# A change to a kernel

A Trainium2 kernel in raw Bass. Each change is traced through the code before it is run; then its result is given, and at the end why.

## The inputs

From the reference program:

~~~python
D_MODEL = 1024
BATCH = 1
SEQ = 512
DEPTH = 1
N_META = 16
BLOCK_Q = 128
A_HEADS = 8
A_HEAD_DIM = 64
A_WIDTH = A_HEADS * A_HEAD_DIM
IDX_HEADS = 8
IDX_DIM = 64
TOPK_MAX = 256
B_HEADS = 8
B_NOPE = 64
B_ROPE = 32
B_V = 64
B_WIDTH = B_HEADS * B_V
Q_LORA = 256
KV_LORA = 128
ROPE_THETA = 10000.0
REL_BUCKETS = 32
REL_MAX_DIST = 128
D_MIX = A_WIDTH + B_WIDTH
IN_SPLITS = (
    A_WIDTH,
    A_WIDTH,
    A_WIDTH,
    A_WIDTH,
    IDX_HEADS * IDX_DIM,
    IDX_DIM,
    IDX_HEADS,
    Q_LORA,
    KV_LORA,
    B_ROPE,
    B_WIDTH,
)
D_IN = sum(IN_SPLITS)
IN_OFFSETS = tuple(int(v) for v in np.cumsum(IN_SPLITS)[:-1])
ALPHA = (2.0 * DEPTH) ** 0.25
BETA = (8.0 * DEPTH) ** -0.25
LN_EPS = 1e-5
RMS_EPS = 1e-6
NEG = float(np.finfo(np.float32).min)
kernel_name = "hymba_dsa_mla_deepnorm"
_drawn_inputs = setup_inputs
def setup_inputs(seed: int = 0) -> dict:
    key = jax.random.key(seed)
    ks = jax.random.split(key, 16)
    f32 = jnp.float32
    nrm = lambda k, shape: jax.random.normal(k, shape, dtype=f32)
    return {
        "x": nrm(ks[0], (BATCH, SEQ, D_MODEL)),
        "meta_tokens": nrm(ks[1], (N_META, D_MODEL)),
        "ln_emb_g": 1.0 + 0.02 * nrm(ks[2], (D_MODEL,)),
        "ln_emb_b": 0.02 * nrm(ks[3], (D_MODEL,)),
        "w_in": nrm(ks[4], (DEPTH, D_MODEL, D_IN)) * D_MODEL ** -0.5,
        "w_uq": nrm(ks[5], (DEPTH, Q_LORA, B_HEADS * (B_NOPE + B_ROPE))) * Q_LORA ** -0.5,
        "q_norm_g": 1.0 + 0.02 * nrm(ks[6], (DEPTH, Q_LORA)),
        "w_ukv": nrm(ks[7], (DEPTH, KV_LORA, B_HEADS * (B_NOPE + B_V))) * KV_LORA ** -0.5,
        "kv_norm_g": 1.0 + 0.02 * nrm(ks[8], (DEPTH, KV_LORA)),
        "rel_bias": 0.2 * nrm(ks[9], (REL_BUCKETS, A_HEADS)),
        "w_out": nrm(ks[10], (DEPTH, D_MIX, D_MODEL)) * (D_MIX ** -0.5) * BETA,
        "ln_post_g": 1.0 + 0.02 * nrm(ks[11], (DEPTH, D_MODEL)),
        "ln_post_b": 0.02 * nrm(ks[12], (DEPTH, D_MODEL)),
    }
def setup_inputs(seed=0):
    import zlib
    import numpy as np
    out = dict(_drawn_inputs(seed))
    spreads = {}
    factors = {'ln_emb_g': 2.732,
     'ln_emb_b': 2.824,
     'q_norm_g': 8.0,
     'kv_norm_g': 8.0,
     'rel_bias': 8.0,
     'ln_post_g': 2.829,
     'ln_post_b': 2.887}
    for name, (base, spread) in spreads.items():
        noise = np.random.default_rng([zlib.crc32(name.encode()), seed]).standard_normal(out[name].shape)
        drawn = base * np.exp(spread * noise) if base else spread * noise
        out[name] = __import__('jax').numpy.asarray(drawn.astype(out[name].dtype))
    for name, factor in factors.items():
        out[name] = (out[name] * factor).astype(out[name].dtype)
    return out
~~~

## The kernel

This version passes the check below. Parts that the changes do not touch are left out, as marked.

~~~python
import math
from contextlib import ExitStack
import concourse.bass as bass
import concourse.mybir as mybir
import numpy as np
F32 = mybir.dt.float32
F32R = mybir.dt.float32r
BF16 = mybir.dt.bfloat16
ALU = mybir.AluOpType
ACT = mybir.ActivationFunctionType
AX_X = mybir.AxisListType.X
P = 128
D = 1024
DC = D // P
META = 16
NQ = 512
T = META + NQ
QT = NQ // P
TILES = [(4, META), (0, P), (1, P), (2, P), (3, P)]
HEADS = 8
HD = 64
PAIRS = HEADS // 2
ROPE = 32
QL = 256
KVL = 128
TOPK = 128
PICKED = TOPK - META
ROUNDS = PICKED // 8
SWAP = [*range(16, 32), *range(16)]
BUCKETS = 32
ALPHA = 2.0 ** 0.25
LN_EPS = 1e-5
RMS_EPS = 1e-6
SCALE_A = HD ** -0.5
SCALE_B = (HD + ROPE) ** -0.5
SCALE_W = HEADS ** -0.5
MASKED = float(2.0 ** 100)
FUTURE = -1e38
TAKEN = -3.4e38
QA, KA, VA, GA, QI, KI, WI, CQ, CKV, KPE, GB = 0, 512, 1024, 1536, 2048, 2560, 2624, 2632, 2888, 3016, 3048
CHUNKS = [(128 * j, min(128, T - 128 * j)) for j in range(5)]
NK = [META + 128 * (i + 1) for i in range(QT)]
POFF = [0, 144, 416, 816]
PW = 1344
SOFF = [800, 0, 1024, 272]
UNITS = [[3, 1, 0], [2]]
CO = [0, 512, 912, 1184, 1328]
IOFF = [896, 1024, 512, 0]
IW = 1280
VECW = 656
RING = 4
RAW = 3
BLOCKS = [("cq", 0), ("cq", 1), ("ckv", 0), ("kk", 0), ("qi", 0), ("qi", 1), ("gate", 0), ("gate", 1), ("qi", 2),
# ... lines 54 to 58 left out
EXTRA = [("out", 4), ("out", 5)]
NB = {b: n for n, b in enumerate(BLOCKS)}
UPQ = [(("uv", 0), 4), (("uqk", 2), 0), (("uqk", 2), 2), (("uqk", 2), 4)]
UPK = [(("uv", 0), 6), (("uv", 0), 7), (("uqk", 2), 6), (("uqk", 2), 7)]
SLOT, PREV = [], []
_pos, _owner = 0, {}
for _b in BLOCKS:
    if _b in EXTRA:
        SLOT.append(RING + EXTRA.index(_b))
        PREV.append(None)
        continue
    SLOT.append(_pos % RING)
# ... lines 71 to 73 left out
LOW_BY_DVE = [b in (("out", 0), ("out", 2), ("out", 4)) for b in BLOCKS]
HIGH_BY_DVE = [b in (("cq", 0), ("cq", 1)) for b in BLOCKS]
def last_reader(b):
    kind, n = BLOCKS[b]
    return {"ckv": ("ckv", 0, 1), "kk": ("kk", 0, 1),
            "uqpe": ("qpe", 1, 0), "uv": ("kn", 1, 1), "uqk": ("kn", 3, 1), "va": ("va", n // 2, 4),
            "ka": ("ka", n, 1), "out": ("out", n, 3)}.get(kind, (kind, n, 0))
def schedule():
    order, loaded = [], [0]
    def need(block, extra=0):
        while loaded[0] < len(BLOCKS) and (loaded[0] <= NB[block] or extra):
            prev = PREV[loaded[0]]
            if (prev is not None and ("J",) + last_reader(prev) not in order
                    or BLOCKS[loaded[0]] in EXTRA and ("S", 2 * HEADS - 1) not in order):
                assert loaded[0] > NB[block], (block, BLOCKS[prev])
                break
            extra -= loaded[0] > NB[block]
            order.append(("W", loaded[0]))
            loaded[0] += 1
    def job(kind, n=0, m=0, extra=1):
        block = {"cq": ("cq", 1), "ckv": ("ckv", 0), "kk": ("kk", 0), "qpe": ("uqpe", 0), "uv": ("uv", 0),
                 "qn": UPQ[n % PAIRS][0], "kn": UPK[n % PAIRS][0], "va": ("va", 2 * n + 1)}.get(kind, (kind, n))
        need(block)
        order.append(("J", kind, n, m))
        need(block, extra)
# ... lines 99 to 117 left out
    halves = [(r, half) for r in range(ROUNDS) for half in range(2)]
    def pick(count):
        for _ in range(min(count, len(halves))):
            order.append(("TOPK", *halves.pop(0)))
# ... lines 122 to 229 left out
ORDER = schedule()
JOBS = [s[1:] for s in ORDER if s[0] == "J"]
NJ = {j: n for n, j in enumerate(JOBS)}
TAIL = min(n for n, j in enumerate(JOBS) if j[0] == "out" and j[1] >= 4)
FRONT = range(NJ["uv", 0, 0], NJ["va", 0, 0] + 1)
def bank_of(j):
    if j in FRONT:
        n = (0, 2, 3, 1)[(j - FRONT[0]) % 4]
        return n if n >= 2 else (FRONT[0] + n) % 2
    if j >= TAIL:
        n = (j - TAIL) % 4
        return n if n >= 2 else (TAIL + n) % 2
    return j % 2
BANK = [bank_of(j) for j in range(len(JOBS))]
PRIOR = [max([i for i in range(j) if BANK[i] == BANK[j]], default=None) for j in range(len(JOBS))]
EMPTY = {"cq": (1, 0), "ckv": (1, 0), "kk": (4, 2), "qi": (1, 1), "gate": (1, 0), "qpe": (0, 2), "uv": (1, 0),
         "qn": (1, 1), "kn": (1, 1), "va": (1, 0), "qa": (2, 2), "ka": (4, 4), "out": (0, 1), "tq": (2, 0)}
BY_ACT, BY_DVE = [0], [0]
# ... lines 248 to 250 left out
BLOCK_OF = {"cq": lambda n, m: [("cq", 0), ("cq", 1)], "ckv": lambda n, m: [("ckv", 0)],
            "kk": lambda n, m: [("kk", 0)], "qpe": lambda n, m: [("uqpe", 0)], "uv": lambda n, m: [("uv", 0)],
            "qn": lambda n, m: [UPQ[n][0]], "kn": lambda n, m: [UPK[n][0]],
            "va": lambda n, m: [("va", 2 * n), ("va", 2 * n + 1)]}
MIXED = [s[1] for s in ORDER if s[0] == "MIX"]
LAST_JOB = [NJ[last_reader(_b)] for _b in range(len(BLOCKS))]
LAST_IN_JOB = max(n for n, j in enumerate(JOBS) if j[0] not in ("out", "tq"))
DROP_ROUNDS = (P - PICKED) // 8
TOPK_HALF = [lambda r: (3,), lambda r: (0, 1, 2) if r < DROP_ROUNDS else (1, 2)]
def topk_count(r, half):
    return 2 * sum(len(TOPK_HALF[half](n)) for n in range(r))
def build(nc, x, meta, ln_emb_g, ln_emb_b, rel_bias, ln_post_g, ln_post_b, weights, gains, onehot, cos_t,
          sin_t, out):
    vec_dram = nc.dram_tensor("bias_vector", (HEADS, VECW), F32, kind="Internal").ap()
    bias_dram = nc.dram_tensor("bias_by_distance", (HEADS, P, VECW), F32, kind="Internal").ap()
    ctx = ExitStack()
    with ctx:
        def sb(name, shape, dt=F32, into=None):
            return (into or ctx).enter_context(nc.sbuf_tensor(name, shape, dt))
        def sem(name):
            return ctx.enter_context(nc.semaphore(name))
        res = sb("res", [P, QT, D])
        hh = sb("hh", [P, DC, T], F32R)
        hl = sb("hl", [P, DC, T], F32R)
        raw = sb("raw", [P, RAW, DC, P])
        wh = sb("wh", [P, DC, RING * P], F32R)
        wl = sb("wl", [P, DC, RING * P], F32R)
        pr = sb("pr", [P, 2, PW])
        pt = sb("pt", [P, 2, PW])
        mix = sb("mix", [P, DC, NQ])
        with ExitStack() as first:
            v_b = sb("v_b", [P, 5, HEADS * HD], into=first)
            iw = sb("iw", [P, IW], into=first)
            tmp = sb("tmp", [P, 2, NQ], into=first)
        mbh = sb("mbh", [P, 4, NQ], F32R)
        mbl = sb("mbl", [P, 4, NQ], F32R)
        pad_m = sb("pad_m", [P, 768])
        qs = sb("qs", [P, 2, 2, NQ], F32R)
        mask = sb("mask", [P, PW], BF16)
        ident = sb("ident", [P, P])
        identb = sb("identb", [P, P], BF16)
# ... lines 292 to 298 left out
        rstd = sb("rstd", [P, 5])
        nmr = sb("nmr", [P, 5])
        ones = sb("ones", [P, P])
        mn = sb("mn", [P, 2, 4])
        den = sb("den", [P, 2, 4])
        rden = sb("rden", [P, 2, 4])
        gain = sb("gain", [P, 2 * DC + 3])
        gcol, bcol = gain[:, 0:DC], gain[:, DC:2 * DC]
        rb = sb("rb", [BUCKETS, HEADS])
        wit = sb("wit", [HEADS, NQ])
        eps_ln = sb("eps_ln", [P, 1])
        eps_rms = sb("eps_rms", [P, 1])
        with ExitStack() as latent:
            k_b = sb("k_b", [96, 2, T], into=latent)
            q_b = sb("q_b", [96, 2, NQ], into=latent)
            cqh = sb("cqh", [P, 2, NQ], F32R, latent)
            cql = sb("cql", [P, 2, NQ], F32R, latent)
            ckh = sb("ckh", [P, T], F32R, latent)
            ckl = sb("ckl", [P, T], F32R, latent)
            qpe = sb("qpe", [P, 2, NQ], into=latent)
            cos_sb = sb("cos_sb", [P, T], into=latent)
# ... lines 320 to 324 left out
        bias = sb("bias", [P, 4, T], into=sparse)
        bm = sb("bm", [P, 2, PW], into=sparse)
        ks = sb("ks", [P, 2, 2, T], F32R, sparse)
        pad = sb("pad", [P, 576], into=sparse)
# ... lines 329 to 342 left out
        ps_s = ctx.enter_context(nc.psum_tensor("ps_s", [P, 1536], F32))
        ps_t = ctx.enter_context(nc.psum_tensor("ps_t", [P, 1024], F32))
        ps_o = ctx.enter_context(nc.psum_tensor("ps_o", [P, 512], F32))
        ps_j = ctx.enter_context(nc.psum_tensor("ps_j", [P, 2, 512], F32))
# ... lines 347 to 362 left out
        w_high_dve = sem("w_high_dve")
        scaled = sem("scaled")
        res_done = sem("res_done")
        zeroed = sem("zeroed")
# ... lines 367 to 370 left out
        h_aff = sem("h_aff")
        h_aff_act = sem("h_aff_act")
        h_high = sem("h_high")
        h_high_act = sem("h_high_act")
        shift = sem("shift")
        ln_pool = sem("ln_pool")
        y_pool = sem("y_pool")
        h_low = sem("h_low")
        meta_s = sem("meta_s")
        vec_mm = sem("vec_mm")
        vec_cp = sem("vec_cp")
        job_mm = sem("job_mm")
        job_act = sem("job_act")
        job_dve = sem("job_dve")
        rope_t = sem("rope_t")
        ss_mm = sem("ss_mm")
        rms_r = sem("rms_r")
        normed = sem("normed")
        low_act = sem("low_act")
        low_dve = sem("low_dve")
        wi_mm = sem("wi_mm")
        wi_cp = sem("wi_cp")
# ... lines 393 to 401 left out
        r_done = sem("r_done")
# ... lines 403 to 418 left out
        def hbank(c):
            return (ps_s[:, 512:1024], ps_o[:, :], ps_t[:, 512:1024], ps_s[:, 1024:1536])[c % 4]
        def ibank(h, u):
            w = (512, 512, 256)[u]
            if h % 2 == 0:
                return ps_s[:, 512 * u:512 * u + w]
            return ps_o[:, 0:w] if u == 2 else ps_t[:, 512 * u:512 * u + w]
        def job_bank(j):
            if BANK[j] >= 2:
                return ps_t[:, 512 * BANK[j] - 1024:512 * BANK[j] - 512]
            return ps_j[:, BANK[j], :]
        def vec_bank(n):
            return (ps_s[0:HEADS, 0:512], ps_t[0:HEADS, P:P + VECW - 512])[n]
        def mixed(low_, c):
            if c < 4:
                return (hl if low_ else hh)[:, c, 0:NQ]
            return (mbl if low_ else mbh)[:, c - 4, :]
        def cells(buf, b):
            kind = BLOCKS[b][0]
            rows = 4 if kind == "uqpe" else DC
            cols = {"kk": HD + ROPE + HEADS}.get(kind, P)
            return buf[:, 0:rows, 0:cols]
        def raw_of(b):
            return cells(raw[:, b % RAW, :, :], b)
        def ring_of(high, b):
            buf, slot = (wh if high else wl), SLOT[b]
            if slot >= RING:
                buf, slot = (wxh if high else wxl), slot - RING
            return cells(buf[:, :, slot * P:slot * P + P], b)
        def low_made(eng, b):
            eng.wait_ge(w_low, max(LOW_BY_DVE[:b + 1].count(False), 2))
            if any(LOW_BY_DVE[:b + 1]):
                eng.wait_ge(w_low_dve, LOW_BY_DVE[:b + 1].count(True))
        def slot_free(eng, b):
            if PREV[b] is not None:
                eng.wait_ge(job_mm, LAST_JOB[PREV[b]] + 1)
            if SLOT[b] >= RING:
                eng.wait_ge(s_min, 8 * HEADS)
        def high_made(eng, b):
            if HIGH_BY_DVE[b]:
                eng.wait_ge(w_high_dve, HIGH_BY_DVE[:b + 1].count(True))
            else:
                eng.wait_ge(w_high, HIGH_BY_DVE[:b + 1].count(False))
        def low_part(eng, b, done):
            high_made(eng, b)
            slot_free(eng, b)
            eng.tensor_tensor(ring_of(False, b), raw_of(b), ring_of(True, b).bitcast(F32),
                              ALU.subtract).then_inc(done, 1)
        def high_part(act, b):
            act.wait_ge(raw_in[b % RAW], 16 * (b // RAW + 1))
            slot_free(act, b)
            act.activation(ring_of(True, b), raw_of(b), ACT.Copy).then_inc(w_high, 1)
        def q_free(act, kind, n):
            if kind == "qi" and n >= 2:
                act.wait_ge(i_mm, 3 * (n - 1))
            if kind == "qa":
                act.wait_ge(i_mm, 3 * PAIRS)
                if n >= 2:
                    act.wait_ge(s_mm, 2 * (HEADS + 2 * n - 2))
        def k_free(act, n):
            if n:
                act.wait_ge(s_mm, 2 * (HEADS + 2 * n))
            else:
                act.wait_ge(s_mm, 2 * HEADS)
                act.wait_ge(job_mm, NJ["kn", PAIRS - 1, 1] + 1)
                act.wait_ge(rope_t, 2)
                act.wait_ge(low_dve, 3)
                act.wait_ge(kp, 5)
                act.wait_ge(qpe_in, 32 * PAIRS)
# ... lines 488 to 518 left out
        def _(pool):
# ... lines 520 to 523 left out
            for buf, value in ((identb[:, :], 0.0), (causal[:, :], 0.0), (ci[:, :], 0.0), (ones[:, :], 1.0),
                               (mask[:, :], 0.0)):
                pool.memset(buf, value).then_inc(made, 1)
            pool.wait_ge(made, 7)
            pool.affine_select(out=identb[:, :], in_=identb[:, :], compare_op=ALU.not_equal, fill=1.0, base=0,
# ... lines 529 to 533 left out
            for stage, *arg in ORDER:
# ... lines 535 to 566 left out
                elif stage == "ZERO":
                    pool.wait_ge(res_done, 2 * QT)
                    for k in range(2):
                        for j in range(1, 5):
                            pool.memset(pt[:, k, CO[j]:CO[j] + META], 0.0).then_inc(zeroed, 1)
                elif stage == "R":
                    g = arg[0]
                    k = g % 2
                    for n, i in enumerate(UNITS[0] + UNITS[1]):
                        a = pr[:, k, POFF[i]:POFF[i] + NK[i]]
                        if n in (0, 3):
                            pool.wait_ge(r_done, 2 * g + (1 if n == 0 else 2))
                        pool.tensor_scalar(a, a, rden[:, k, n:n + 1], 1.0, ALU.mult, ALU.mult).then_inc(scaled, 1)
                elif stage == "FOLD":
                    h = arg[0]
                    pool.wait_ge(bias_in[h], 16)
                    if h == 0:
                        pool.wait_ge(masked, QT + 1)
                    if h >= 2:
                        pool.wait_ge(s_min, 4 * (HEADS + h - 1))
                    for i in range(QT):
                        s = slice(POFF[i], POFF[i] + NK[i])
                        pool.tensor_tensor(bm[:, h % 2, s], bias[:, h % 4, T - NK[i]:T], mask[:, s],
# ... lines 590 to 605 left out
        def _(act):
            def spread_bias(h):
                src = bass.AP(bias_dram.tensor, h * P * VECW, [[VECW - 1, P], [1, T]])
                if h >= 4:
                    act.wait_ge(folded, QT * (h - 3))
                act.dma_start(bias[:, h % 4, :], src).then_inc(bias_in[h], 16)
            for n in range(6):
                if n < 5:
# ... lines 614 to 623 left out
            for c in range(DC):
# ... lines 625 to 629 left out
                else:
                    act.wait_ge(h_aff, c // 2 + 1)
                act.activation(hh[:, c, META:T], hbank(c), ACT.Copy).then_inc(h_high, 1)
                if c == 3:
                    high_part(act, 2)
            for stage, *arg in ORDER:
# ... lines 636 to 638 left out
                elif stage == "J":
# ... lines 640 to 661 left out
                        q_free(act, kind, n)
                        for e in range(2):
                            act.activation(qs[0:HD, n % 2, e, :], bank[HD * e:HD * e + HD, :], ACT.Copy,
                                           scale=-SCALE_A).then_inc(job_act, 1)
                    elif kind == "gate":
                        if n == 0:
                            act.wait_ge(vec_out, 16)
                        act.activation(mix[:, n, :], bank, ACT.Silu).then_inc(job_act, 1)
                    elif kind == "uv":
                        r = CHUNKS[m][1]
                        act.activation(v_b[0:r, m, :], bank[0:r, :], ACT.Copy).then_inc(job_act, 1)
                    elif kind == "qn":
                        if n:
                            act.wait_ge(s_mm, 4 * n)
                        act.activation(q_b[0:HD, 0, :], bank[0:HD, :], ACT.Copy, scale=-SCALE_B).then_inc(job_act, 1)
                    elif kind == "kn":
                        if n:
                            act.wait_ge(s_mm, 4 * n)
                        act.activation(k_b[0:HD, 0, 264 * m:264 * m + 264], bank[0:HD, 0:264],
                                       ACT.Copy).then_inc(job_act, 1)
                    elif kind == "va":
                        r = CHUNKS[m][1]
                        if n == 0 and m == 0:
                            act.wait_ge(i_mm, 3 * PAIRS)
                            act.wait_ge(i_add, 4)
                        act.activation(v_a[0:r, m, 256 * n:256 * n + 256], bank[0:r, 0:256],
                                       ACT.Copy).then_inc(job_act, 1)
                    elif kind == "tq":
                        k = n % 2
                        act.activation(pt[:, k, CO[2] + META:CO[2] + META + 256], bank[:, 0:256],
                                       ACT.Copy).then_inc(job_act, 1)
                        act.activation(pt[:, k, CO[3] + META:CO[3] + META + P], bank[:, 256:384],
                                       ACT.Copy).then_inc(job_act, 1)
                    elif kind == "ka":
# ... lines 696 to 708 left out
                elif stage == "BIAS":
# ... lines 710 to 712 left out
                    act.wait_ge(rope_t, 2)
                    act.wait_ge(low_dve, 3)
                    act.wait_ge(kp, 5)
                    act.wait_ge(qpe_in, 32 * PAIRS)
# ... lines 717 to 737 left out
                elif stage == "CAST":
                    act.wait_ge(normed, 3)
                    act.activation(ckh[:, :], ckv_t, ACT.Copy).then_inc(low_act, 1)
                elif stage == "WI":
                    act.wait_ge(wi_mm, 1)
# ... lines 743 to 769 left out
                elif stage == "TP":
# ... lines 771 to 773 left out
                    if g >= 2:
                        act.wait_ge(o_mm, g // 2)
                    act.activation(pt[:, k, 0:512], ps_t[:, 0:512], ACT.Copy).then_inc(t_act, 1)
                elif stage == "MIX":
                    c = arg[0]
# ... lines 779 to 798 left out
        def _(dve):
# ... lines 800 to 802 left out
            for n in range(6):
                if n < 5:
                    t, r = TILES[n]
                    src = x_meta if t == 4 else res[:, t, :]
                    dve.wait_ge(x_in[t], 16)
                    dve.bn_stats(st[0:r, t, 0, :], src[0:r, 0:512]).then_inc(bn_s, 1)
                    dve.bn_stats(st[0:r, t, 1, :], src[0:r, 512:1024]).then_inc(bn_s, 1)
                if n:
                    u, q = TILES[n - 1]
# ... lines 812 to 820 left out
            mt = iw[:, 1024:1024 + P].rearrange("p (c n) -> p c n", c=DC)
            pm = ps_t[:, 0:P].rearrange("p (c n) -> p c n", c=DC)
            dve.wait_ge(par_in, 32)
            dve.wait_ge(x_t, 1)
# ... lines 825 to 827 left out
            dve.wait_ge(meta_s, 2)
            dve.tensor_copy(hh[:, :, 0:META], mt).then_inc(meta_s, 1)
            dve.wait_ge(meta_s, 3)
            dve.tensor_tensor(hl[:, :, 0:META], mt, hh[:, :, 0:META].bitcast(F32), ALU.subtract).then_inc(meta_s, 1)
            for n in range(2):
                dve.wait_ge(raw_in[n], 16)
                dve.tensor_copy(ring_of(True, n), raw_of(n)).then_inc(w_high_dve, 1)
            for n in range(DC + 1):
                if n < DC and n % 2 == 0:
                    dve.wait_ge(x_t, n + 2)
                    dve.tensor_scalar(hbank(n), hbank(n), gcol[:, n:n + 1], bcol[:, n:n + 1], ALU.mult,
                                      ALU.add).then_inc(h_aff, 1)
                if n:
                    c = n - 1
                    dve.wait_ge(h_high, c + 1)
                    dve.tensor_tensor(hl[:, c, META:T], hbank(c), hh[:, c, META:T].bitcast(F32),
                                      ALU.subtract).then_inc(h_low, 1)
            for stage, *arg in ORDER:
                if stage == "W":
                    if LOW_BY_DVE[arg[0]]:
                        low_part(dve, arg[0], w_low_dve)
                elif stage == "J":
                    kind, n, m = arg
                    j = NJ[kind, n, m]
                    bank = job_bank(j)
                    if EMPTY[kind][1]:
                        dve.wait_ge(job_mm, j + 1)
# ... lines 855 to 893 left out
                    elif kind == "qn":
                        if n:
                            dve.wait_ge(s_mm, 4 * n)
                        dve.tensor_scalar(q_b[0:HD, 1, :], bank[HD:P, :], -SCALE_B, None, ALU.mult).then_inc(job_dve, 1)
                    elif kind == "kn":
                        if n:
# ... lines 900 to 923 left out
                elif stage == "FLIP":
                    dve.wait_ge(i_add, 4 * HEADS)
                    dve.tensor_scalar(drop_back, iw[:, IOFF[0]:IOFF[0] + P], -1.0, None, ALU.mult).then_inc(flipped, 1)
                elif stage == "NORM":
                    n = arg[0]
# ... lines 929 to 931 left out
                    for x, c in ((cq_t[:, 0, :], 0), (cq_t[:, 1, :], 1)) if n == 0 else ((ckv_t, 2),):
                        dve.scalar_tensor_tensor(out=x, in0=x, scalar=gain[:, 2 * DC + c:2 * DC + c + 1], in1=(rq, rkv)[n],
                                                 op0=ALU.mult, op1=ALU.mult).then_inc(normed, 1)
                elif stage == "CAST":
                    for x, high, low_, c in (((cq_t[:, 0, :], cqh[:, 0, :], cql[:, 0, :], 0),
                                              (cq_t[:, 1, :], cqh[:, 1, :], cql[:, 1, :], 1)) if arg[0] == 0
                                             else ((ckv_t, ckh[:, :], ckl[:, :], 2),)):
                        dve.wait_ge(low_act, c + 1)
                        dve.tensor_tensor(low_, x, high.bitcast(F32), ALU.subtract).then_inc(low_dve, 1)
                elif stage == "I":
                    h = arg[0]
                    if h == 0:
                        dve.wait_ge(wi_cp, 1)
                        dve.wait_ge(made, 10)
                        dve.wait_ge(vec_mm, 2)
                    for n, (i, u) in enumerate([(3, 0), (2, 1), (0, 1), (1, 2)]):
                        s = slice(IOFF[i], IOFF[i] + P * (i + 1))
                        a = IOFF[i] - 512 * u
                        dve.wait_ge(i_relu, 3 * h + u + 1)
# ... lines 951 to 955 left out
                elif stage == "TOPK":
                    r, half = arg
                    tiles, done = TOPK_HALF[half](r), topk[half]
                    if r == 0:
                        dve.wait_ge(i_add, 4 * HEADS)
                        dve.wait_ge(flipped, 1)
                    for n, i in enumerate(tiles):
                        a = iw[:, IOFF[i]:IOFF[i] + P * (i + 1)] if i else drop[:, :]
                        if r:
# ... lines 965 to 981 left out
                elif stage == "S":
# ... lines 983 to 991 left out
                    for u, tiles in enumerate(UNITS):
                        dve.wait_ge(s_mm, 2 * g + u + 1)
                        for i in tiles:
                            src = ps_s[:, SOFF[i]:SOFF[i] + NK[i]]
                            if g < HEADS:
                                last = dve.tensor_reduce(mn[:, k, n:n + 1], src, AX_X, ALU.min)
                            else:
                                last = dve.tensor_tensor_reduce(pr[:, k, POFF[i]:POFF[i] + NK[i]], src,
                                                                bm[:, k, POFF[i]:POFF[i] + NK[i]], 1.0, 3e38,
                                                                ALU.add, ALU.min, mn[:, k, n:n + 1])
                            last.then_inc(s_min, 1)
                            n += 1
                elif stage == "R":
                    g = arg[0]
                    k = g % 2
                    if g >= 2:
                        dve.wait_ge(scaled, 4 * (g - 1))
                    for u, (a, b) in enumerate([(0, 3), (3, 4)]):
                        dve.wait_ge(e_done, 4 * g + b)
                        dve.reciprocal(rden[:, k, a:b], den[:, k, a:b]).then_inc(r_done, 1)
                elif stage == "TP":
                    g = arg[0]
                    k = g % 2
                    if g == 0:
                        dve.wait_ge(zeroed, 8)
                    if g >= 2:
                        dve.wait_ge(o_mm, g // 2)
                    dve.wait_ge(t_mm, 2 * g + 2)
                    dve.tensor_copy(pt[:, k, CO[1] + META:CO[1] + META + 384], ps_t[:, 512:896])
                    sm = ps_t[0:META, 896:1024].rearrange("p (i c) -> p i c", i=QT)[:, :, META:2 * META]
                    for i in range(QT):
                        last = dve.tensor_copy(pt[0:META, k, CO[i + 1]:CO[i + 1] + META], sm[:, i, :])
                    last.then_inc(t_dve, 1)
                elif stage == "PV" and arg[1]:
                    c = (arg[0] + PAIRS) % DC
                    dve.wait_ge(o_mm, arg[0] + 1)
                    dve.wait_ge(job_act, BY_ACT[NJ["gate", c, 0] + 1])
                    dve.tensor_tensor(mix[:, c, :], ps_o[:, :], mix[:, c, :], ALU.mult).then_inc(o_mix, 1)
                elif stage == "MIXL" or stage == "MIX" and arg[0] < 4:
                    c = arg[0]
                    dve.wait_ge(mix_h, MIXED.index(c) + 1)
                    if c >= 4:
                        dve.wait_ge(masked, QT + 1)
                        dve.wait_ge(rope_t, 2)
                    dve.tensor_tensor(mixed(True, c), mix[:, c, :], mixed(False, c).bitcast(F32),
                                      ALU.subtract).then_inc(mix_l, 1)
                elif stage == "LNA":
# ... lines 1039 to 1089 left out
        def _(pe):
# ... lines 1091 to 1098 left out
            for n, (a, b) in enumerate([(0, 512), (512, VECW)]):
                if n:
                    pe.wait_ge(meta_s, 1)
                pe.matmul(vec_bank(n), rb[:, :], oh_sb[:, a:b], start=True, stop=True).then_inc(vec_mm, 1)
            pe.wait_ge(xn_done, 5)
            def spread(c):
                for t in range(QT):
                    last = pe.transpose(hbank(c)[:, t * P:(t + 1) * P], res[:, t, c * P:(c + 1) * P], ident[:, :])
                last.then_inc(x_t, 1)
# ... lines 1108 to 1110 left out
            pe.wait_ge(meta_s, 4)
            def passes(dst, weights, states, rows, flip=False, ready=None, part=(True, True)):
                (wa, wb), (ha, hb) = weights, states
                n, count = 0, 3 * len(rows)
                for r in rows:
                    if ready:
                        ready(r)
                    for w, h in ((wa, ha), (wa, hb), (wb, ha)):
                        a, b = (h(r), w(r)) if flip else (w(r), h(r))
                        last = pe.matmul(dst, a, b, start=n == 0 and part[0], stop=n == count - 1 and part[1])
                        n += 1
                return last
            def both(high, low_, f):
                return (lambda r: f(high, r)), (lambda r: f(low_, r))
            def output_part(n, m, start, end):
                high, low_, s = wh, wl, SLOT[NB["out", n]] * P
                if s >= RING * P:
                    high, low_, s = wxh, wxl, s - RING * P
                base = 4 if n < 4 else 0
                def ready(i):
                    pe.wait_ge(mix_h, MIXED.index(base + i) + 1)
                    pe.wait_ge(mix_l, MIXED.index(base + i) + 1)
                dst = job_bank(NJ["out", n, m])[:, 0:256].rearrange("p (a n) -> p a n", a=2)
                return passes(dst, both(high, low_, lambda x, i: x[:, 2 * i:2 * i + 2, s:s + P]),
                              both(False, True, lambda x, i: mixed(x, base + i)[:, m * P:m * P + P]), range(start, end),
                              flip=True, ready=ready if n in (0, 4, 5) and m == 0 else None, part=(start == 0, end == 4))
            def bank_free(j):
                if PRIOR[j] is None and BANK[j] >= 2:
                    pe.wait_ge(i_add, 4 * HEADS)
                elif BANK[j] >= 2 and j >= TAIL > PRIOR[j]:
                    pe.wait_ge(t_act, 2 * HEADS)
                    pe.wait_ge(t_dve, 2 * HEADS)
                elif PRIOR[j] is not None:
                    pe.wait_ge(job_act, BY_ACT[PRIOR[j] + 1])
                    if BY_DVE[PRIOR[j] + 1]:
                        pe.wait_ge(job_dve, BY_DVE[PRIOR[j] + 1])
            for stage, *arg in ORDER:
# ... lines 1148 to 1154 left out
                elif stage == "J":
# ... lines 1156 to 1167 left out
                    if kind == "cq":
                        if n == 0:
                            high_made(pe, b)
                            for c in range(DC - 1):
                                pe.wait_ge(h_high, c + 1)
                                for k in range(2):
                                    pe.matmul(ps_j[:, k, :], wh[:, c, k * P:k * P + P], hh[:, c, META:T], start=c == 0,
# ... lines 1175 to 1177 left out
                                for k in range(2):
                                    pe.matmul(ps_j[:, k, :], wl[:, c, k * P:k * P + P], hh[:, c, META:T], start=False,
                                              stop=False)
                                pe.wait_ge(h_low, c + 1)
                                for k in range(2):
                                    pe.matmul(ps_j[:, k, :], wh[:, c, k * P:k * P + P], hl[:, c, META:T],
                                              start=False, stop=False)
                                if c < 4:
                                    spread(c + 4)
                            pe.wait_ge(h_high, DC)
                            pe.wait_ge(h_low, DC)
                            for k in range(2):
                                for w, x in ((wh, hh), (wl, hh), (wh, hl)):
                                    last = pe.matmul(ps_j[:, k, :], w[:, DC - 1, k * P:k * P + P], x[:, DC - 1, META:T],
                                                     start=False, stop=x is hl)
                                last.then_inc(job_mm, 1)
                        continue
                    high_made(pe, b)
                    low_made(pe, b)
                    bank_free(j)
                    s = SLOT[first] * P
                    if kind in ("va", "out"):
                        w = 256
                        if kind == "out":
                            early = n in (4, 5) and m == 0
                            last = output_part(n, m, 3 if early else 0, 4)
                        else:
                            t0, r = CHUNKS[m]
                            last = passes(bank[0:r, 0:w], both(wh, wl, lambda x, c: x[:, c, s:s + w]),
                                          both(hh, hl, lambda x, c: x[:, c, t0:t0 + r]), range(DC), flip=True)
                    elif kind in ("qi", "qa", "gate"):
                        last = passes(bank, both(wh, wl, lambda x, c: x[:, c, s:s + P]),
                                      both(hh, hl, lambda x, c: x[:, c, META:T]), range(DC))
                    elif kind in ("ckv", "kk", "ka"):
                        r = HD + ROPE + HEADS if kind == "kk" else P
                        last = passes(bank[0:r, 0:264], both(wh, wl, lambda x, c: x[:, c, s:s + r]),
                                      both(hh, hl, lambda x, c: x[:, c, 264 * m:264 * m + 264]), range(DC))
                    elif kind in ("qpe", "qn"):
                        if kind == "qpe" and n == 0:
                            pe.wait_ge(low_act, 2)
                            pe.wait_ge(low_dve, 2)
                        row = 2 * n if kind == "qpe" else UPQ[n][1]
                        last = passes(bank, both(wh, wl, lambda x, c: x[:, row + c, s:s + P]),
                                      both(cqh, cql, lambda x, c: x[:, c, :]), range(2))
                    elif kind == "kn":
                        last = passes(bank[:, 0:264], both(wh, wl, lambda x, c: x[:, UPK[n][1], s:s + P]),
                                      both(ckh, ckl, lambda x, c: x[:, 264 * m:264 * m + 264]), range(1))
                    elif kind == "uv":
                        t0, r = CHUNKS[m]
                        if m == 0:
                            pe.wait_ge(low_act, 3)
                            pe.wait_ge(low_dve, 3)
                        last = passes(bank[0:r, :].rearrange("p (a n) -> p a n", a=4),
                                      both(wh, wl, lambda x, c: x[:, 0:4, s:s + P]),
                                      both(ckh, ckl, lambda x, c: x[:, t0:t0 + r]), range(1), flip=True)
                    last.then_inc(job_mm, 1)
                elif stage == "SS":
                    pe.wait_ge(made, 6)
                    if arg[0] == 0:
                        pe.wait_ge(vec_cp, 2)
                        pe.wait_ge(squared, 2)
                        for c in range(2):
                            last = pe.matmul(ps_s[:, 0:NQ], ones[:, :], cq_sq[:, c, :], start=c == 0, stop=c == 1)
                    else:
                        pe.wait_ge(squared, 4)
                        for m in range(2):
                            last = pe.matmul(ps_s[:, 512 + 512 * m:776 + 512 * m], ones[:, :],
                                             ckv_sq[:, 264 * m:264 * m + 264], start=True, stop=True)
                    last.then_inc(ss_mm, 1)
                elif stage == "WI":
# ... lines 1248 to 1277 left out
                elif stage == "S":
# ... lines 1279 to 1292 left out
                    for u, tiles in enumerate(UNITS):
# ... lines 1294 to 1299 left out
                        for i in tiles:
                            for a, b in ([(0, 240), (240, 528)] if i == 3 else [(0, NK[i])]):
                                dst = ps_s[:, SOFF[i] + a:SOFF[i] + b]
                                if g < HEADS:
                                    pe.matmul(dst, q_b[:, e, i * P:(i + 1) * P], k_b[:, e, a:b], start=i >= 2,
                                              stop=b <= NK[i] - 144, skip_group_check=True)
                                else:
                                    for v in range(2):
                                        last = pe.matmul(dst, qs[:, p % 2, e, i * P:(i + 1) * P], ks[:, e, v, a:b],
                                                         start=v == 0, stop=v == 1)
                        if g < HEADS:
                            for i in tiles:
                                a = SOFF[i] + NK[i] - 144
                                last = pe.matmul(ps_s[:, a:a + 144], identb[:, :], causal[:, :], start=False, stop=True,
                                                 skip_group_check=True)
                        last.then_inc(s_mm, 1)
                elif stage == "TP":
                    g = arg[0]
                    src = pr[:, g % 2, :]
                    pe.wait_ge(scaled, 4 * g + 4)
                    if g:
                        pe.wait_ge(t_act, g)
                    else:
                        pe.wait_ge(job_act, BY_ACT[FRONT[-1] + 1])
                        pe.wait_ge(job_dve, BY_DVE[FRONT[-1] + 1])
                    for i in range(QT):
                        last = pe.transpose(ps_t[:, i * P:(i + 1) * P], src[:, POFF[i]:POFF[i] + P], ident[:, :])
                    last.then_inc(t_mm, 1)
                    if g:
                        pe.wait_ge(t_dve, g)
                    for i in range(1, QT):
                        pe.transpose(ps_t[:, 512 + (i - 1) * P:512 + i * P], src[:, POFF[i] + P:POFF[i] + 2 * P],
                                     ident[:, :])
                    for i in range(QT):
                        a = POFF[i] + P * (i + 1)
                        last = pe.transpose(ps_t[0:META, 896 + 32 * i:928 + 32 * i], src[96:P, a:a + META],
                                            ident[96:P, 96:P])
                    last.then_inc(t_mm, 1)
                elif stage == "PV":
                    n, part = arg
                    v = v_b if n < PAIRS else v_a
                    if part == 0:
                        if n == 0:
                            pe.wait_ge(wi_cp, 1)
                            pe.wait_ge(job_act, BY_ACT[NJ["uv", 0, 4] + 1])
                        else:
                            pe.wait_ge(o_mix, n)
                        if n == PAIRS:
                            pe.wait_ge(job_act, BY_ACT[NJ["va", 1, 4] + 1])
                        pe.wait_ge(t_act, 2 * n + 2)
                        pe.wait_ge(job_act, BY_ACT[NJ["tq", 2 * n + 1, 0] + 1])
                        pe.wait_ge(t_dve, 2 * n + 2)
                    for j, (t0, r) in list(enumerate(CHUNKS))[1 if part else 0:None if part else 1]:
                        q0 = max(0, P * j - META)
                        for e in range(2):
                            c = HD * (2 * (n % PAIRS) + e)
                            last = pe.matmul(ps_o[HD * e:HD * e + HD, q0:NQ], v[0:r, j, c:c + HD],
                                             pt[0:r, e, CO[j]:CO[j] + NQ - q0], start=j == 0, stop=j == 4)
                    if part:
                        last.then_inc(o_mm, 1)
def weight_blocks(w_in, w_uq, w_ukv, w_out):
    got = np.zeros((len(BLOCKS), P, DC, P), np.float32)
# ... lines 1362 to 1364 left out
    wukv = w_ukv[0].reshape(P, HEADS, 2 * HD)
    for b, (kind, n) in enumerate(BLOCKS):
        if kind == "kk":
            got[b, :, :, 0:HD] = win[:, :, KI:KI + HD]
# ... lines 1369 to 1389 left out
def tables():
    half = BUCKETS // 2
    k = np.arange(VECW)
    dist = np.maximum(np.where(k <= T, NK[-1] - P - k, NK[-1] - P + VECW - k), 0)
    far = half + (np.log(np.maximum(dist, 1).astype(np.float32) / np.float32(half))
                  / np.float32(math.log(128 / half)) * np.float32(BUCKETS - half)).astype(np.int32)
    bucket = np.where(dist < half, dist, np.minimum(far, BUCKETS - 1))
    onehot = (np.arange(BUCKETS)[:, None] == bucket[None, :]).astype(np.float32)
    freq = np.float32(10000.0) ** (-np.arange(0, ROPE, 2, dtype=np.float32) / np.float32(ROPE))
    ang = np.arange(T, dtype=np.float32)[None, :] * freq.astype(np.float32)[:, None]
    cos, sin = np.cos(ang), np.sin(ang)
    return onehot, np.tile(np.concatenate([cos, cos]), (4, 1)), np.tile(np.concatenate([-sin, sin]), (4, 1))
NAMES = ["x", "meta_tokens", "ln_emb_g", "ln_emb_b", "rel_bias", "ln_post_g", "ln_post_b"]
def kernel(**inputs):
# ... lines 1404 to 1413 left out
    args = [nc.dram_tensor(n, a.shape, mybir.dt.from_np(a.dtype), kind="ExternalInput").ap()
            for n, a in arrays.items()]
    out = nc.dram_tensor("out", (1, NQ, D), F32, kind="ExternalOutput").ap()
# ... lines 1417 to 1420 left out
~~~

## The check

Each version is built for the chip and then run in the instruction-level simulator with its race detector on. The run must end, and the outputs must be finite and agree with the reference within bounds. A version can fail by a data race, a semaphore race, a deadlock, NaN or inf, wrong values, a read of memory that it has not written, or a refusal by the build. The simulator fills memory that was never written with NaN and refuses most reads of bytes that still belong to an earlier tile.

## Change 1, to the kernel above

~~~diff
--- before.py
+++ after.py
@@ -39,6 +39,7 @@
 TAKEN = -3.4e38
 QA, KA, VA, GA, QI, KI, WI, CQ, CKV, KPE, GB = 0, 512, 1024, 1536, 2048, 2560, 2624, 2632, 2888, 3016, 3048
 CHUNKS = [(128 * j, min(128, T - 128 * j)) for j in range(5)]
+KEYS = [r if j < QT else 2 * r for j, (t0, r) in enumerate(CHUNKS)]
 NK = [META + 128 * (i + 1) for i in range(QT)]
 POFF = [0, 144, 416, 816]
 PW = 1344
@@ -275,7 +276,7 @@
         raw = sb("raw", [P, RAW, DC, P])
         wh = sb("wh", [P, DC, RING * P], F32R)
         wl = sb("wl", [P, DC, RING * P], F32R)
-        pr = sb("pr", [P, 2, PW])
+        pr = sb("pr", [P, 2, PW + META])
         pt = sb("pt", [P, 2, PW])
         mix = sb("mix", [P, DC, NQ])
         with ExitStack() as first:
@@ -305,6 +306,8 @@
         gain = sb("gain", [P, 2 * DC + 3])
         gcol, bcol = gain[:, 0:DC], gain[:, DC:2 * DC]
         rb = sb("rb", [BUCKETS, HEADS])
+        ht = sb("ht", [P, DC, 2 * META], F32R)
+        ct = sb("ct", [P, 2 * META], F32R)
         wit = sb("wit", [HEADS, NQ])
         eps_ln = sb("eps_ln", [P, 1])
         eps_rms = sb("eps_rms", [P, 1])
@@ -377,6 +380,8 @@
         y_pool = sem("y_pool")
         h_low = sem("h_low")
         meta_s = sem("meta_s")
+        tails = sem("tails")
+        doubled = sem("doubled")
         vec_mm = sem("vec_mm")
         vec_cp = sem("vec_cp")
         job_mm = sem("job_mm")
@@ -577,6 +582,8 @@
                         if n in (0, 3):
                             pool.wait_ge(r_done, 2 * g + (1 if n == 0 else 2))
                         pool.tensor_scalar(a, a, rden[:, k, n:n + 1], 1.0, ALU.mult, ALU.mult).then_inc(scaled, 1)
+                    pool.wait_ge(scaled, 4 * g + 1)
+                    pool.tensor_copy(pr[96:P, k, PW:PW + META], pr[96:P, k, PW - META:PW]).then_inc(doubled, 1)
                 elif stage == "FOLD":
                     h = arg[0]
                     pool.wait_ge(bias_in[h], 16)
@@ -668,7 +675,7 @@
                             act.wait_ge(vec_out, 16)
                         act.activation(mix[:, n, :], bank, ACT.Silu).then_inc(job_act, 1)
                     elif kind == "uv":
-                        r = CHUNKS[m][1]
+                        r = KEYS[m]
                         act.activation(v_b[0:r, m, :], bank[0:r, :], ACT.Copy).then_inc(job_act, 1)
                     elif kind == "qn":
                         if n:
@@ -680,7 +687,7 @@
                         act.activation(k_b[0:HD, 0, 264 * m:264 * m + 264], bank[0:HD, 0:264],
                                        ACT.Copy).then_inc(job_act, 1)
                     elif kind == "va":
-                        r = CHUNKS[m][1]
+                        r = KEYS[m]
                         if n == 0 and m == 0:
                             act.wait_ge(i_mm, 3 * PAIRS)
                             act.wait_ge(i_add, 4)
@@ -842,6 +849,9 @@
                     dve.wait_ge(h_high, c + 1)
                     dve.tensor_tensor(hl[:, c, META:T], hbank(c), hh[:, c, META:T].bitcast(F32),
                                       ALU.subtract).then_inc(h_low, 1)
+            for buf, x, count in ((hh, 0, h_high), (hl, META, h_low)):
+                dve.wait_ge(count, DC)
+                dve.tensor_copy(ht[:, :, x:x + META], buf[:, :, T - META:T]).then_inc(tails, 1)
             for stage, *arg in ORDER:
                 if stage == "W":
                     if LOW_BY_DVE[arg[0]]:
@@ -938,6 +948,10 @@
                                              else ((ckv_t, ckh[:, :], ckl[:, :], 2),)):
                         dve.wait_ge(low_act, c + 1)
                         dve.tensor_tensor(low_, x, high.bitcast(F32), ALU.subtract).then_inc(low_dve, 1)
+                    if arg[0] == 1:
+                        dve.wait_ge(low_dve, 3)
+                        for buf, x in ((ckh, 0), (ckl, META)):
+                            dve.tensor_copy(ct[:, x:x + META], buf[:, T - META:T]).then_inc(tails, 1)
                 elif stage == "I":
                     h = arg[0]
                     if h == 0:
@@ -1018,9 +1032,10 @@
                         dve.wait_ge(o_mm, g // 2)
                     dve.wait_ge(t_mm, 2 * g + 2)
                     dve.tensor_copy(pt[:, k, CO[1] + META:CO[1] + META + 384], ps_t[:, 512:896])
-                    sm = ps_t[0:META, 896:1024].rearrange("p (i c) -> p i c", i=QT)[:, :, META:2 * META]
                     for i in range(QT):
-                        last = dve.tensor_copy(pt[0:META, k, CO[i + 1]:CO[i + 1] + META], sm[:, i, :])
+                        r = META if i < QT - 1 else 2 * META
+                        a = 896 + 32 * i + META
+                        last = dve.tensor_copy(pt[0:r, k, CO[i + 1]:CO[i + 1] + META], ps_t[0:r, a:a + META])
                     last.then_inc(t_dve, 1)
                 elif stage == "PV" and arg[1]:
                     c = (arg[0] + PAIRS) % DC
@@ -1203,8 +1218,15 @@
                             last = output_part(n, m, 3 if early else 0, 4)
                         else:
                             t0, r = CHUNKS[m]
-                            last = passes(bank[0:r, 0:w], both(wh, wl, lambda x, c: x[:, c, s:s + w]),
-                                          both(hh, hl, lambda x, c: x[:, c, t0:t0 + r]), range(DC), flip=True)
+                            if m == QT:
+                                pe.wait_ge(tails, 2)
+                                for c in range(DC):
+                                    for w_ in (wh, wl):
+                                        last = pe.matmul(bank[0:2 * r, 0:w], ht[:, c, :], w_[:, c, s:s + w],
+                                                         start=c == 0 and w_ is wh, stop=c == DC - 1 and w_ is wl)
+                            else:
+                                last = passes(bank[0:r, 0:w], both(wh, wl, lambda x, c: x[:, c, s:s + w]),
+                                              both(hh, hl, lambda x, c: x[:, c, t0:t0 + r]), range(DC), flip=True)
                     elif kind in ("qi", "qa", "gate"):
                         last = passes(bank, both(wh, wl, lambda x, c: x[:, c, s:s + P]),
                                       both(hh, hl, lambda x, c: x[:, c, META:T]), range(DC))
@@ -1227,9 +1249,15 @@
                         if m == 0:
                             pe.wait_ge(low_act, 3)
                             pe.wait_ge(low_dve, 3)
-                        last = passes(bank[0:r, :].rearrange("p (a n) -> p a n", a=4),
-                                      both(wh, wl, lambda x, c: x[:, 0:4, s:s + P]),
-                                      both(ckh, ckl, lambda x, c: x[:, t0:t0 + r]), range(1), flip=True)
+                        if m == QT:
+                            pe.wait_ge(tails, 4)
+                            for w_ in (wh, wl):
+                                last = pe.matmul(bank[0:2 * r, :].rearrange("p (a n) -> p a n", a=4), ct[:, :],
+                                                 w_[:, 0:4, s:s + P], start=w_ is wh, stop=w_ is wl)
+                        else:
+                            last = passes(bank[0:r, :].rearrange("p (a n) -> p a n", a=4),
+                                          both(wh, wl, lambda x, c: x[:, 0:4, s:s + P]),
+                                          both(ckh, ckl, lambda x, c: x[:, t0:t0 + r]), range(1), flip=True)
                     last.then_inc(job_mm, 1)
                 elif stage == "SS":
                     pe.wait_ge(made, 6)
@@ -1317,6 +1345,7 @@
                     g = arg[0]
                     src = pr[:, g % 2, :]
                     pe.wait_ge(scaled, 4 * g + 4)
+                    pe.wait_ge(doubled, g + 1)
                     if g:
                         pe.wait_ge(t_act, g)
                     else:
@@ -1332,7 +1361,8 @@
                                      ident[:, :])
                     for i in range(QT):
                         a = POFF[i] + P * (i + 1)
-                        last = pe.transpose(ps_t[0:META, 896 + 32 * i:928 + 32 * i], src[96:P, a:a + META],
+                        r = META if i < QT - 1 else 2 * META
+                        last = pe.transpose(ps_t[0:r, 896 + 32 * i:928 + 32 * i], src[96:P, a:a + r],
                                             ident[96:P, 96:P])
                     last.then_inc(t_mm, 1)
                 elif stage == "PV":
@@ -1349,7 +1379,7 @@
                         pe.wait_ge(t_act, 2 * n + 2)
                         pe.wait_ge(job_act, BY_ACT[NJ["tq", 2 * n + 1, 0] + 1])
                         pe.wait_ge(t_dve, 2 * n + 2)
-                    for j, (t0, r) in list(enumerate(CHUNKS))[1 if part else 0:None if part else 1]:
+                    for j, r in list(enumerate(KEYS))[1 if part else 0:None if part else 1]:
                         q0 = max(0, P * j - META)
                         for e in range(2):
                             c = HD * (2 * (n % PAIRS) + e)
~~~

### Trace

1. The hunks, in order.
- `KEYS` = [128, 128, 128, 128, 32]; `QT` = 4, `CHUNKS[4]` = (512, 16).
- `pr` rows grow from 1344 to 1360 columns.
- New F32R buffers `ht` [128, 8, 32] and `ct` [128, 32].
- New semaphores `tails`, `doubled`.
- Pool "R": waits `scaled`, copies `pr[96:P, k, 1328:1344]` to `1344:1360`, increments `doubled`.
- ACT "uv" and "va": evacuate `KEYS[m]` rows.
- DVE prologue: copies columns 512:528 of `hh`, `hl` into `ht`; `tails` +2.
- DVE "CAST" 1: the same from `ckh`, `ckl` into `ct`; `tails` +2.
- DVE "TP": the tile 3 copy moves 32 rows of `ps_t` into `pt`.
- PE "va" and "uv" at m = 4: `ht`, `ct` stationary, output `bank[0:32]`.
- PE "TP": waits `doubled`; the tile 3 tail transpose takes 32 columns.
- PE "PV": chunk 4 contracts over 32 rows.

2. The arithmetic. In "va" 4, output rows 0:16 are hh·(wh+wl) and rows 16:32 are hl·(wh+wl), summed over 8 chunks with `start` on the first of 16 matmuls. "PV" multiplies them by `pt[0:32, e, 1328:1344]` (q0 = 496, width 16). With rows 16:32 of `pt` equal to rows 0:16, the sum is p·(hh+hl)(wh+wl), the old value plus the small hl·wl term. "uv" has the same form in two matmuls onto a [32, 4, 128] view, 512 columns, one bank.

3. The Pool copy. Is tile 3 scaled before it is copied? `UNITS[0] + UNITS[1]` = [3, 1, 0, 2], so tile 3 is n = 0 and gives increment 4g+1 of `scaled`: 1 at g = 0, 33 at g = 8, 61 at g = 15. `pool.wait_ge(scaled, 4 * g + 1)` matches, and only Pool increments `scaled`. Tile 3 spans 816:1344, so 1328:1344 is its last 16 keys. The copy is SBUF to SBUF in fp32, starting at partition 96; source and destination are disjoint. The scalings n = 1..3 still in flight write 144:416, 0:144 and 416:816, away from both.

4. Overwriting `pr[96:P, k, 1344:1360]` at head g. The earlier reader is the PE tail transpose of head g−2. The copy follows `r_done`, which follows `e_done` 4g+3, so it comes after the exp that overwrote `pr[:, k]` for head g. That overwrite has to be ordered after "TP" g−2, whose last transpose already read 1328:1344; the wait is in left-out lines. The new columns are read by that same last transpose, which carries the `t_mm` increment, so they inherit that order.

5. A new reader of 1328:1344: does the head g+2 write wait for the Pool copy of head g? `pe.wait_ge(doubled, g + 1)` puts the copy before all transposes of "TP" g, and the later write follows those as in step 4. `doubled` gains one per "R": 1 for g = 0, 16 for g = 15. Pool's only new wait is on its own increment, so no cycle forms. The "tq" job on PE is left out.

6. The tail transpose, i = 3: a = 816 + 512 = 1328, r = 32, source `src[96:128, 1328:1360]`, inside 1360. Output `ps_t[0:32, 992:1024]`, the identity unchanged at [32, 32]. It stays in the second `ps_t` bank and in quadrant 0, behind `pe.wait_ge(t_dve, g)`. DVE then reads a = 896 + 96 + 16 = 1008, `ps_t[0:32, 1008:1024]`, all freshly written, after `t_mm` 2g+2. For i = 0..2, a = 912, 944, 976, equal to the removed `sm` view.

7. The `pt` write `pt[0:32, k, 1328:1344]`. Rows 16:32 were zeroed by "ZERO" (j = 4); `dve.wait_ge(zeroed, 8)` at g = 0 orders that. The reader is "PV" of the earlier pair, covered by `dve.wait_ge(o_mm, g // 2)`. This copy is `last` and carries `t_dve`, which "PV" waits for at 2n+2. ACT's "tq" writes 928:1184 and 1200:1328, disjoint.

8. `ht`. `h_high` reaches 8 after ACT's eight `hh[:, c, META:T]` copies, `h_low` reaches 8 after DVE's eight subtractions; both waits use `DC` = 8 and cover columns 512:528. DVE already waited `h_high` 8 at c = 7, so nothing new can block. `hh` and `hl` are later overwritten through `mixed`, columns 0:512 only, which misses 512:528.

9. `ct`. `low_dve` is 3 once `ckl` is written, given "CAST" 0 first, as PE's `low_dve, 2` for "qpe" implies. `ckh` is covered by `dve.wait_ge(low_act, c + 1)` with c = 2. Do the latent bytes get reused under the copy? `bias`, `bm`, `ks` come after `latent` closes, and the release waits name `low_dve, 3`, which fires before the two new copies. `k_free` also waits `s_mm, 2 * HEADS` and "kn" 3; FRONT starts at "uv" 0, and "PV" 0 needs "uv" 4. "uv" 4 waits `tails` 4 on PE. `k_free` is covered if "uv" 4 precedes "kn" 3 or the eighth "S" in `ORDER`; `v_b` is needed by "PV" 0, well before then. The full "BIAS" waits and `schedule` are left out; those waits already had to cover PE's reads of `ckh` in the later "kn" jobs.

10. `tails` counts. DVE alone increments: 1, 2 in the prologue, 3, 4 at "CAST" 1. The Trainium skill (PSUM — Partial Sum Buffer) gives the VectorE queue as strict FIFO, and `h_low`-style waits sit between the two groups, so 2 means `ht` and 4 means `ct`. "uv" 0 already waits `low_dve` 3, so waiting 4 adds no cycle.

11. Wider evacuation. ACT reads `bank[0:32]`, all written by the new matmuls. It writes `v_b[0:32, 4, :]` and `v_a[0:32, 4, ...]`. `v_b` is [128, 5, 512] and shares space with `mbh`/`mbl`, written at "MIX" and "MIXL" after the "PV" readers. The shape of `v_a` is left out; chunks 0 to 3 use 128 partitions of it. "PV" waits on "uv" 4 and "va" (1, 4) by `job_act`, counts unchanged.

12. Legality and space. The F32R to F32R `tensor_copy` on DVE writes the rounded type the matmul needs; whether DVE reads an F32R input without `bitcast(F32)` the Trainium skill does not say, and the other printed reads use the bitcast. The F32R matmuls output 32 partitions from 0. Growth per partition: 128 + 1024 + 128 = 1280 bytes. The existing pads suggest a tight layout, and the insertion shifts `latent` and `sparse` together; the total cannot be formed since buffers are left out.

13. Weighing. No printed line shows a certain fault. The riskiest new access is the tail transpose reading `pr[96:128, 1344:1360]`, closed by `pe.wait_ge(doubled, g + 1)`, whose copy is closed by `scaled` 4g+1. Residual risks are a build refusal over space or the F32R read, then a race on reused latent bytes. The forecast is a pass.

Verdict before the run: it passes the check (chance of passing: 66 in 100).

### Result

The version failed with a data race.

~~~text
RaceCondition: Serialization hazard (Pool instruction with Q7 core 6 reading SBUF partitions 96-111 then Pool instruction with Q7 core 0 reading SBUF partitions 96-111): the earlier instruction is Pool instruction #60 and engine Pool is only synchronized with Pool instructions through #57 when the current instruction issues; two Q7 cores both reading, or both writing, the same 16 SBUF partitions at the same time can corrupt data and hang the Pool engine (seen on trn2 hardware). Make the Pool engine wait for the earlier instruction's completion before it issues the current one.
Earlier instruction:
I-292 :  PL TensorScalarPtr wait:S[r_done]>=2 out=[dt.float32@pr_set+416:[[2720, 128], [1, 400]]] in=[dt.float32@pr_set+416:[[2720, 128], [1, 400]], dt.float32@rden_set+3:[[8, 128], [1, 1]], 1] op0=AluOpType.mult reverse0=False op1=AluOpType.mult reverse1=False apply_transpose=False is_tensor_scalar_addr=False is_scalar_tensor_tensor=False is_tensor_tensor_scan=False negate_second_output=False  update:S[scaled]++1
Current instruction:
I-294 :  PL TensorCopy wait:S[scaled]>=1 out=[dt.float32@pr_set+262464:[[2720, 32], [1, 16]]] in=[dt.float32@pr_set+262448:[[2720, 32], [1, 16]]]  update:S[doubled]++1
~~~

## Trying a fix

The message pairs I-294, the new copy waiting for `scaled` 1, with I-292, Pool instruction #60: its offset 416 and `rden_set+3` make it the n = 3 scaling of tile 2 at g = 0. The wait proves only n = 0, #57; n = 1 to 3 may still run. Cores are counted from the operand's start partition. Starting at 0, I-292 uses core 6 on partitions 96-111; the copy, offset 262448 = 96·2720 + 1328, uses core 0 there. Disjoint columns do not help. The line starting at `pr[96:P` set this off, and later full-width Pool work could meet the copy likewise. A repair can keep one core per partition group or wait both before and after. Copying all 128 partitions does the former in both directions; no other printed Pool operand starts above partition 0.

~~~diff
--- before.py
+++ after.py
@@ -584,5 +584,5 @@
                         pool.tensor_scalar(a, a, rden[:, k, n:n + 1], 1.0, ALU.mult, ALU.mult).then_inc(scaled, 1)
                     pool.wait_ge(scaled, 4 * g + 1)
-                    pool.tensor_copy(pr[96:P, k, PW:PW + META], pr[96:P, k, PW - META:PW]).then_inc(doubled, 1)
+                    pool.tensor_copy(pr[:, k, PW:PW + META], pr[:, k, PW - META:PW]).then_inc(doubled, 1)
                 elif stage == "FOLD":
                     h = arg[0]
~~~

The copy now starts at partition 0, so core 6 serves 96-111 in it and in the scalings on both sides. Tile 3 was scaled on all 128 partitions before `scaled` 4g+1, so no unwritten bytes are read; the extra 96 rows have no reader, and counts and space stay unchanged. The run stopped at the first "R", so faults later, in the 32-row tail or in reused latent bytes, could still show. A pass is likelier. Chance of passing: 83 in 100.

The patched version passed the check.

The run confirms that the widened copy clears the hazard at every head and that the check finds no second fault behind it; the patched version was not run on a chip. The patch cures the fault without a new wait, so the copy may still overlap scalings n = 1 to 3. It gives up only the narrow copy: rows 0:96 of the extra columns are written for no printed reader. That no Pool instruction in the left-out lines meets the copy on another core rests on the run alone.

## Why change 1 failed

The deciding rule comes from the message and from how Pool divides its work: cores are counted from the operand's start partition, and the Trainium skill (GPSIMD Engine Reference) warns that consecutive Pool instructions are no barrier between cores. Before the change, the printed Pool instructions on `pr` all spanned 128 partitions from 0, so each partition group kept one core. On trn2 the clash can corrupt data and hang the engine; whether cores meet depends on timing.

The trace in hindsight. Step 3 went wrong. It noted "starting at partition 96" and closed with "The scalings n = 1..3 still in flight write 144:416, 0:144 and 416:816, away from both." Those numbers are right, but the step compared columns only. It took disjoint bytes as enough for Pool instructions to overlap, and did not ask which cores a 32-partition copy uses.

The printed code showed both ingredients: `pr[96:P, ...]` beside `a = pr[:, k, ...]`, and a wait for 4g+1 where the group ends at 4g+4. The skill's warning about unordered Q7 cores should have kept the question open.

Step 13 carried the miss on: it said "No printed line shows a certain fault", took the copy as closed by `scaled` 4g+1, and ranked the PE transpose as the riskiest access. Its residual risks (space, the F32R read, latent bytes) stand unchanged in the patched version and raised nothing in the check.

To carry over. When an added or changed Pool instruction and other Pool instructions have operands that start at different partitions and share a group of 16, list the earlier ones its wait leaves in flight and the later ones that may start before it ends, and compare partitions and Q7 cores, not only bytes. Disjoint columns do not clear it.
